# Moving the expert-weight step (gate times GELU, and its spread into the stationary operand) from the scalar engine to the vector engine, with a later softmax slot

A Trainium2 kernel in raw Bass, reviewed for correctness before it was run.

## The reference

~~~python
import math
import jax
import jax.numpy as jnp
from jax import lax
import numpy as np
D_MODEL = 1024
BATCH = 1
SEQ = 512
DEPTH = 2
N_EVEN = (DEPTH + 1) // 2
N_ODD = DEPTH // 2
HGRN_HEADS = 4
HGRN_DK = 128
HGRN_DV = 128
HGRN_QK_WIDTH = HGRN_HEADS * HGRN_DK
HGRN_V_WIDTH = HGRN_HEADS * HGRN_DV
HGRN_CHUNK = 32
S5_WIDTH = D_MODEL // 2
S5_GROUP = 16
S5_GROUPS = S5_WIDTH // S5_GROUP
S5_STATE = 64
EVEN_PROJ = 2 * HGRN_QK_WIDTH + 2 * HGRN_V_WIDTH + S5_WIDTH
EVEN_MIX = HGRN_V_WIDTH + S5_WIDTH
GDN_HEADS = 8
GDN_DK = 128
GDN_DV = 128
GDN_QK = GDN_HEADS * GDN_DK
GDN_V = GDN_HEADS * GDN_DV
GDN_CONV = 4
GDN_CHUNK = 64
ODD_PROJ = 2 * GDN_QK + 2 * GDN_V + 2 * GDN_HEADS
PEER_HEADS = 8
PEER_NKEYS = 128
PEER_EXPERTS = PEER_NKEYS * PEER_NKEYS
PEER_DKEY = 256
PEER_DHALF = PEER_DKEY // 2
PEER_TOPK = 16
PEER_BLOCK = 128
RMS_EPS = 1e-6
L2_EPS = 1e-6
kernel_name = 'hybrid_hgrn2_s5_gdn_peer'
def rmsnorm(x, w):
    x32 = x.astype(jnp.float32)
    y = x32 * lax.rsqrt(jnp.mean(x32 * x32, axis=-1, keepdims=True) + RMS_EPS)
    return (y * w.astype(jnp.float32)).astype(x.dtype)
def l2norm(x):
    return x * lax.rsqrt(jnp.sum(x * x, axis=-1, keepdims=True) + L2_EPS)
def to_chunks(t, c):
    b, s, h, d = t.shape
    return t.reshape(b, s // c, c, h, d).transpose(1, 0, 3, 2, 4)
def from_chunks(t):
    n, b, h, c, d = t.shape
    return t.transpose(1, 0, 3, 2, 4).reshape(b, n * c, h, d)
def scalar_chunks(t, c):
    b, s, h = t.shape
    return t.reshape(b, s // c, c, h).transpose(1, 0, 3, 2)
def hgrn2_mixer(q_raw, f_raw, i_raw, g_raw, lower_bound, gn_w):
    bsz, s, _ = q_raw.shape
    c = HGRN_CHUNK
    hk = (bsz, s, HGRN_HEADS, HGRN_DK)
    hv = (bsz, s, HGRN_HEADS, HGRN_DV)
    lb = lower_bound.astype(jnp.float32).reshape(HGRN_HEADS, HGRN_DK)
    q = jax.nn.silu(q_raw.reshape(hk)) * (HGRN_DK ** -0.5)
    f = lb + (1.0 - lb) * jax.nn.sigmoid(f_raw.reshape(hk))
    qc = to_chunks(q, c)
    kc = to_chunks(1.0 - f, c)
    vc = to_chunks(i_raw.reshape(hv), c)
    cum = jnp.cumsum(to_chunks(jnp.log(f), c), axis=3)
    cum_last = cum[:, :, :, -1:, :]
    q_e = qc * jnp.exp(cum)
    k_e = kc * jnp.exp(-cum)
    k_dec = kc * jnp.exp(cum_last - cum)
    tot = jnp.exp(cum_last[:, :, :, 0, :])
    causal = jnp.tril(jnp.ones((c, c), dtype=bool))
    att = jnp.where(causal, jnp.einsum('nbhtd,nbhsd->nbhts', q_e, k_e), 0.0)
    o_intra = jnp.einsum('nbhts,nbhse->nbhte', att, vc)
    def step(state, inp):
        q_n, k_n, v_n, tot_n = inp
        o_n = jnp.einsum('bhtd,bhde->bhte', q_n, state)
        state = tot_n[..., None] * state + jnp.einsum('bhtd,bhte->bhde', k_n, v_n)
        return state, o_n
    s0 = jnp.zeros((bsz, HGRN_HEADS, HGRN_DK, HGRN_DV), jnp.float32)
    _, o_inter = lax.scan(step, s0, (q_e, k_dec, vc, tot))
    o = from_chunks(o_intra + o_inter)
    o = rmsnorm(o, gn_w) * jax.nn.silu(g_raw.reshape(hv))
    return o.reshape(bsz, s, HGRN_V_WIDTH)
def _complex_affine_combine(e1, e2):
    a1r, a1i, b1r, b1i = e1
    a2r, a2i, b2r, b2i = e2
    ar = a1r * a2r - a1i * a2i
    ai = a1r * a2i + a1i * a2r
    br = a2r * b1r - a2i * b1i + b2r
    bi = a2r * b1i + a2i * b1r + b2i
    return (ar, ai, br, bi)
def s5_mixer(u, a_re, a_im, log_dt, b_re, b_im, c_re, c_im, d_skip, glu_w):
    f32 = jnp.float32
    bsz, s, _ = u.shape
    a_re, a_im, b_re, b_im, c_re, c_im = (t.astype(f32) for t in (a_re, a_im, b_re, b_im, c_re, c_im))
    ug = u.reshape(bsz, s, S5_GROUPS, S5_GROUP)
    dt = jnp.exp(log_dt.astype(f32))[:, None]
    mag = jnp.exp(a_re * dt)
    abar_re = mag * jnp.cos(a_im * dt)
    abar_im = mag * jnp.sin(a_im * dt)
    den = a_re * a_re + a_im * a_im
    coef_re = ((abar_re - 1.0) * a_re + abar_im * a_im) / den
    coef_im = (abar_im * a_re - (abar_re - 1.0) * a_im) / den
    bb_re = coef_re[..., None] * b_re - coef_im[..., None] * b_im
    bb_im = coef_re[..., None] * b_im + coef_im[..., None] * b_re
    bu_re = jnp.einsum('bsgp,gnp->bsgn', ug, bb_re)
    bu_im = jnp.einsum('bsgp,gnp->bsgn', ug, bb_im)
    shape = (1, s, S5_GROUPS, S5_STATE)
    elems = (jnp.broadcast_to(abar_re, shape), jnp.broadcast_to(abar_im, shape), bu_re, bu_im)
    _, _, x_re, x_im = lax.associative_scan(_complex_affine_combine, elems, axis=1)
    y = (jnp.einsum('bsgn,gpn->bsgp', x_re, c_re) - jnp.einsum('bsgn,gpn->bsgp', x_im, c_im)
         + d_skip.astype(f32) * ug)
    y = jax.nn.gelu(y.reshape(bsz, s, S5_WIDTH), approximate=False)
    return y * jax.nn.sigmoid(y @ glu_w.astype(f32))
def gated_deltanet_mixer(qkv_raw, z_raw, beta_raw, a_raw, conv_w, a_log, dt_bias, gn_w):
    f32 = jnp.float32
    bsz, s, ch = qkv_raw.shape
    c = GDN_CHUNK
    qkv = lax.conv_general_dilated(qkv_raw, conv_w.astype(f32)[:, None, :], window_strides=(1,),
                                   padding=[(GDN_CONV - 1, 0)], dimension_numbers=('NWC', 'WIO', 'NWC'),
                                   feature_group_count=ch)
    qkv = jax.nn.silu(qkv)
    q, k, v = jnp.split(qkv, [GDN_QK, 2 * GDN_QK], axis=-1)
    q = l2norm(q.reshape(bsz, s, GDN_HEADS, GDN_DK)) * (GDN_DK ** -0.5)
    k = l2norm(k.reshape(bsz, s, GDN_HEADS, GDN_DK))
    v = v.reshape(bsz, s, GDN_HEADS, GDN_DV)
    beta = jax.nn.sigmoid(beta_raw)
    g = -jnp.exp(a_log.astype(f32)) * jax.nn.softplus(a_raw + dt_bias.astype(f32))
    qc, kc, vc = to_chunks(q, c), to_chunks(k, c), to_chunks(v, c)
    bc = scalar_chunks(beta, c)[..., None]
    decay = jnp.cumsum(scalar_chunks(g, c), axis=-1)
    incl = jnp.tril(jnp.ones((c, c), dtype=bool))
    strict = jnp.tril(jnp.ones((c, c), dtype=bool), -1)
    diff = decay[..., :, None] - decay[..., None, :]
    lmask = jnp.where(incl, jnp.exp(jnp.where(incl, diff, 0.0)), 0.0)
    kb = kc * bc
    a_mat = jnp.where(strict, jnp.einsum('nbhtd,nbhsd->nbhts', kb, kc) * lmask, 0.0)
    eye = jnp.eye(c, dtype=a_mat.dtype)
    t_inv = lax.linalg.triangular_solve(a_mat + eye, jnp.broadcast_to(eye, a_mat.shape),
                                        left_side=True, lower=True)
    value = jnp.einsum('nbhts,nbhse->nbhte', t_inv, vc * bc)
    k_cum = jnp.einsum('nbhts,nbhsd->nbhtd', t_inv, kb * jnp.exp(decay)[..., None])
    attn = jnp.einsum('nbhtd,nbhsd->nbhts', qc, kc) * lmask
    q_dec = qc * jnp.exp(decay)[..., None]
    k_tail = kc * jnp.exp(decay[..., -1:] - decay)[..., None]
    tot = jnp.exp(decay[..., -1])
    def step(state, inp):
        value_n, kcum_n, attn_n, qdec_n, ktail_n, tot_n = inp
        v_new = value_n - jnp.einsum('bhtd,bhde->bhte', kcum_n, state)
        o_n = jnp.einsum('bhtd,bhde->bhte', qdec_n, state) + jnp.einsum('bhts,bhse->bhte', attn_n, v_new)
        state = tot_n[..., None, None] * state + jnp.einsum('bhtd,bhte->bhde', ktail_n, v_new)
        return state, o_n
    s0 = jnp.zeros((bsz, GDN_HEADS, GDN_DK, GDN_DV), f32)
    _, o = lax.scan(step, s0, (value, k_cum, attn, q_dec, k_tail, tot))
    o = from_chunks(o)
    o = rmsnorm(o, gn_w) * jax.nn.silu(z_raw.reshape(bsz, s, GDN_HEADS, GDN_DV))
    return o.reshape(bsz, s, GDN_V)
def peer_ffn(xn, w_q, sub_keys, u_tab, v_tab):
    bsz, s, d = xn.shape
    n_tok = bsz * s
    xt = xn.reshape(n_tok, d)
    q = (xt @ w_q).astype(jnp.float32).reshape(n_tok, PEER_HEADS, 2, PEER_DHALF)
    scores = jnp.einsum('thcd,ckd->thck', q, sub_keys.astype(jnp.float32))
    top_s, top_i = lax.top_k(scores, PEER_TOPK)
    n_cand = PEER_TOPK * PEER_TOPK
    cand_s = (top_s[:, :, 0, :, None] + top_s[:, :, 1, None, :]).reshape(n_tok, PEER_HEADS, n_cand)
    cand_e = (top_i[:, :, 0, :, None] * PEER_NKEYS + top_i[:, :, 1, None, :]).reshape(n_tok, PEER_HEADS, n_cand)
    sel_s, sel_pos = lax.top_k(cand_s, PEER_TOPK)
    expert_id = jnp.take_along_axis(cand_e, sel_pos, axis=-1).reshape(n_tok, PEER_HEADS * PEER_TOPK)
    gate = jax.nn.softmax(sel_s, axis=-1).reshape(n_tok, PEER_HEADS * PEER_TOPK)
    nb = n_tok // PEER_BLOCK
    def block(args):
        xb, eb, gb = args
        act = jax.nn.gelu(jnp.einsum('td,tkd->tk', xb, u_tab[eb]).astype(jnp.float32), approximate=False)
        return jnp.einsum('tk,tkd->td', (gb * act).astype(xb.dtype), v_tab[eb])
    out = lax.map(block, (xt.reshape(nb, PEER_BLOCK, d),
                          expert_id.reshape(nb, PEER_BLOCK, PEER_HEADS * PEER_TOPK),
                          gate.reshape(nb, PEER_BLOCK, PEER_HEADS * PEER_TOPK)))
    return out.reshape(bsz, s, d)
def setup_inputs(seed: int = 0) -> dict:
    key = jax.random.key(seed)
    k = jax.random.split(key, 27)
    f32 = jnp.float32
    def nrm(kk, shape, scale):
        return scale * jax.random.normal(kk, shape, f32)
    state_idx = jnp.arange(S5_STATE, dtype=f32)
    dt_gdn = jnp.exp(jax.random.uniform(k[21], (N_ODD, GDN_HEADS), f32, math.log(1e-3), math.log(1e-1)))
    return {
        'x': nrm(k[0], (BATCH, SEQ, D_MODEL), 1.0),
        'norm_mix_w': 1.0 + nrm(k[1], (DEPTH, D_MODEL), 0.02),
        'norm_ffn_w': 1.0 + nrm(k[2], (DEPTH, D_MODEL), 0.02),
        'norm_out_w': 1.0 + nrm(k[3], (D_MODEL,), 0.02),
        'ev_in_w': nrm(k[4], (N_EVEN, D_MODEL, EVEN_PROJ), D_MODEL ** -0.5),
        'ev_out_w': nrm(k[5], (N_EVEN, EVEN_MIX, D_MODEL), EVEN_MIX ** -0.5),
        'hgrn_lb': nrm(k[6], (N_EVEN + 1, HGRN_QK_WIDTH), 0.1),
        'hgrn_gn_w': 1.0 + nrm(k[7], (N_EVEN, HGRN_DV), 0.02),
        's5_a_re': -0.5 + nrm(k[8], (N_EVEN, S5_GROUPS, S5_STATE), 0.01),
        's5_a_im': jnp.pi * state_idx + nrm(k[9], (N_EVEN, S5_GROUPS, S5_STATE), 0.01),
        's5_log_dt': jax.random.uniform(k[10], (N_EVEN, S5_GROUPS), f32, math.log(1e-3), math.log(1e-1)),
        's5_b_re': nrm(k[11], (N_EVEN, S5_GROUPS, S5_STATE, S5_GROUP), (2 * S5_GROUP) ** -0.5),
        's5_b_im': nrm(k[12], (N_EVEN, S5_GROUPS, S5_STATE, S5_GROUP), (2 * S5_GROUP) ** -0.5),
        's5_c_re': nrm(k[13], (N_EVEN, S5_GROUPS, S5_GROUP, S5_STATE), 0.5),
        's5_c_im': nrm(k[14], (N_EVEN, S5_GROUPS, S5_GROUP, S5_STATE), 0.5),
        's5_d': nrm(k[15], (N_EVEN, S5_GROUPS, S5_GROUP), 1.0),
        's5_glu_w': nrm(k[16], (N_EVEN, S5_WIDTH, S5_WIDTH), S5_WIDTH ** -0.5),
        'od_in_w': nrm(k[17], (N_ODD, D_MODEL, ODD_PROJ), D_MODEL ** -0.5),
        'od_out_w': nrm(k[18], (N_ODD, GDN_V, D_MODEL), GDN_V ** -0.5),
        'gdn_conv_w': nrm(k[19], (N_ODD, GDN_CONV, 2 * GDN_QK + GDN_V), GDN_CONV ** -0.5),
        'gdn_a_log': jnp.log(jax.random.uniform(k[20], (N_ODD, GDN_HEADS), f32, 1.0, 16.0)),
        'gdn_dt_bias': dt_gdn + jnp.log(-jnp.expm1(-dt_gdn)),
        'gdn_gn_w': 1.0 + nrm(k[22], (N_ODD, GDN_DV), 0.02),
        'peer_wq': nrm(k[23], (DEPTH, D_MODEL, PEER_HEADS * PEER_DKEY), D_MODEL ** -0.5),
        'peer_sub_keys': nrm(k[24], (DEPTH, 2, PEER_NKEYS, PEER_DHALF), PEER_DHALF ** -0.5),
        'peer_u': nrm(k[25], (DEPTH, PEER_EXPERTS, D_MODEL), D_MODEL ** -0.5),
        'peer_v': nrm(k[26], (DEPTH, PEER_EXPERTS, D_MODEL), PEER_HEADS ** -0.5),
    }
def reference(x, norm_mix_w, norm_ffn_w, norm_out_w, ev_in_w, ev_out_w, hgrn_lb, hgrn_gn_w,
              s5_a_re, s5_a_im, s5_log_dt, s5_b_re, s5_b_im, s5_c_re, s5_c_im, s5_d, s5_glu_w,
              od_in_w, od_out_w, gdn_conv_w, gdn_a_log, gdn_dt_bias, gdn_gn_w,
              peer_wq, peer_sub_keys, peer_u, peer_v):
    lb_all = jnp.cumsum(jax.nn.softmax(hgrn_lb.astype(jnp.float32), axis=0), axis=0)
    even_splits = [HGRN_QK_WIDTH, 2 * HGRN_QK_WIDTH, 2 * HGRN_QK_WIDTH + HGRN_V_WIDTH,
                   2 * HGRN_QK_WIDTH + 2 * HGRN_V_WIDTH]
    odd_splits = [2 * GDN_QK + GDN_V, 2 * GDN_QK + 2 * GDN_V, 2 * GDN_QK + 2 * GDN_V + GDN_HEADS]
    h = x
    for layer in range(DEPTH):
        j = layer // 2
        hn = rmsnorm(h, norm_mix_w[layer])
        if layer % 2 == 0:
            proj = (hn @ ev_in_w[j]).astype(jnp.float32)
            q_raw, f_raw, i_raw, g_raw, u_raw = jnp.split(proj, even_splits, axis=-1)
            o_a = hgrn2_mixer(q_raw, f_raw, i_raw, g_raw, lb_all[j], hgrn_gn_w[j])
            o_b = s5_mixer(u_raw, s5_a_re[j], s5_a_im[j], s5_log_dt[j], s5_b_re[j], s5_b_im[j],
                           s5_c_re[j], s5_c_im[j], s5_d[j], s5_glu_w[j])
            mixed = jnp.concatenate([o_a, o_b], axis=-1).astype(h.dtype) @ ev_out_w[j]
        else:
            proj = (hn @ od_in_w[j]).astype(jnp.float32)
            qkv_raw, z_raw, beta_raw, a_raw = jnp.split(proj, odd_splits, axis=-1)
            o_c = gated_deltanet_mixer(qkv_raw, z_raw, beta_raw, a_raw, gdn_conv_w[j], gdn_a_log[j],
                                       gdn_dt_bias[j], gdn_gn_w[j])
            mixed = o_c.astype(h.dtype) @ od_out_w[j]
        h = h + mixed
        h = h + peer_ffn(rmsnorm(h, norm_ffn_w[layer]), peer_wq[layer], peer_sub_keys[layer],
                         peer_u[layer], peer_v[layer])
    return rmsnorm(h, norm_out_w)
_drawn_inputs = setup_inputs
def setup_inputs(seed=0):
    import zlib
    import numpy as np
    out = dict(_drawn_inputs(seed))
    spreads = {}
    factors = {}
    for name, (base, spread) in spreads.items():
        noise = np.random.default_rng([zlib.crc32(name.encode()), seed]).standard_normal(out[name].shape)
        drawn = base * np.exp(spread * noise) if base else spread * noise
        out[name] = jnp.asarray(drawn.astype(out[name].dtype))
    for name, factor in factors.items():
        out[name] = (out[name] * factor).astype(out[name].dtype)
    return out
~~~

## The kernel before

This version passed the check below.

Parts that the change does not touch are left out, as marked.

~~~python
import math
from contextlib import ExitStack
import concourse.bass as bass
from concourse import mybir
F32 = mybir.dt.float32
I32 = mybir.dt.int32
U32 = mybir.dt.uint32
ALU = mybir.AluOpType
ACT = mybir.ActivationFunctionType
AX = mybir.AxisListType
P = 128
D = 1024
T = 512
DC = D // P
TT = T // P
HG = 4
HC = 32
NCH = T // HC
ST = 16
GH = 8
PH = 8
NK = 128
TOPK = 16
E = NK * NK
EPS = 1e-6
HGRN_SCALE = 128 ** -0.5
GDN_SCALE = 128 ** -0.5
TWO_PI_HI = 6.28125
TWO_PI_LO = 6.283185307179586 - 6.28125
ROUND = 12582912.0
LOWEST = -3.0e38
NS = 8
NS_LONG = 15
PAIRS = 4
HEADS = PH * TT
GT = 2 * P
ROUNDS = 2 * HEADS
ROUTE_SLOT = 9
NSLOT = 4
SMALL = [("norm_w", 5 * DC), ("s5_are", ST), ("s5_aim", ST), ("s5_ldt", ST), ("s5_d", 4),
         ("lb", 8), ("gn", 2), ("conv", 96), ("ab", 16), ("ba_w", DC * 16), ("keys", 4 * NK)]
SMALL_AT = {}
# ... lines 43 to 46 left out
NSMALL = _at
ARENA = 42888
# ... lines 49 to 68 left out
PROJ = [("u", i) for i in range(4)] + [(hd, j) for hd in range(HG) for j in range(4)]
PROJ_N = {(g, x): 20 * g + n for g in range(2) for n, x in enumerate(sorted(PROJ, key=lambda x: proj_at(g, x)))}
# ... lines 71 to 77 left out
SPREAD = {"even": (1, 8, 1.05), 0: (16 * 17, 16 * 17, 1.0), 1: (16 * 33, 16 * 33, 1.0)}
# ... lines 79 to 94 left out
LONG_FROM = 46 * TOPK
def slot_of(at):
    return at % NS if at < LONG_FROM else (at - LONG_FROM) % NS_LONG
SLOT_BEFORE, SLOT_USE = {}, {}
# ... lines 99 to 135 left out
WROUND = [int(x[0] // TOPK) for x in weight_order()]
WEIGHTS = [x[2:] for x in weight_order()]
WSLOT = {(x[0], x[1]): n for n, x in enumerate(WEIGHTS)}
# ... lines 139 to 151 left out
SIDE = {x: n for n, x in enumerate(side_order())}
SIDE_MM = {}
# ... lines 154 to 167 left out
def trunk(nc, xT, wall, glu_w, s5_b, s5_bt, s5_c, small, uv_tab, out):
    ctx = ExitStack()
    with ctx:
        def sb(name, shape, dt=F32):
            return ctx.enter_context(nc.sbuf_tensor(name, shape, dt))
        def sem(name):
            return ctx.enter_context(nc.semaphore(name))
# ... lines 175 to 189 left out
        xps = [ctx.enter_context(nc.psum_tensor(f"xps{i}", [P, 2, T], F32)) for i in range(2)]
        ps = [xps[i // 2][:, i % 2, :] for i in range(4)]
        ps += [ctx.enter_context(nc.psum_tensor(f"ps{i}", [P, T], F32)) for i in range(4, 8)]
# ... lines 193 to 299 left out
        lowm = mask32
        wdiag = scr[:, 0, 0:GT].rearrange("p (b j c) -> p b j c", b=PAIRS, j=2)
        cand = scr[:, 1, GT:T]
        hot2 = scr[:, 2, 0:GT].rearrange("p (a b) -> p a b", a=TOPK)
# ... lines 304 to 308 left out
        trt, nrt = rt[:, 0:GT], rt[:, GT:T]
        swap, place = sel[:, 0:P], sel[:, P:P + 32]
        in_block = sel[:, P + 32:P + 36].rearrange("p (h j) -> p h j", h=2).unsqueeze(2).to_broadcast([P, 2, TOPK, 2])
        na = cols[:, 16:24]
        dec_c, beta_c, kbe_c, tail_c, tot_c, g_c, gt0, gt1 = (
# ... lines 314 to 320 left out
        def tl(j):
            return slice(P * j, P * j + P)
        def own_tokens(gi):
            return slice(GT * (gi % 2), GT * (gi % 2) + GT)
        def rcol(i, n, dt=F32):
            return cols[:, i:i + n].bitcast(dt) if dt is not F32 else cols[:, i:i + n]
        top_v = rcol(64, 32).rearrange("p (c k) -> p c k", c=2)
        top_i = rcol(96, 32, U32).rearrange("p (c k) -> p c k", c=2)
        top_f = rcol(128, 32).rearrange("p (c k) -> p c k", c=2)
        sel_v, sel_p = rcol(160, TOPK), rcol(176, TOPK, U32)
        sel_a, sel_b = rcol(192, TOPK, U32), rcol(208, TOPK, U32)
        pos_a, pos_b = rcol(224, TOPK), rcol(240, TOPK)
        exp_a, exp_b = rcol(256, TOPK), rcol(272, TOPK)
        soft_e, soft_m, soft_s = rcol(288, TOPK), rcol(304, 1), rcol(305, 1)
        ids = [rcol(320 + 16 * i, TOPK, U32) for i in range(2)]
        gate = [rcol(352 + 16 * i, TOPK) for i in range(2)]
        dots = [rcol(384 + 16 * i, TOPK) for i in range(2)]
        gelu = [rcol(416 + 16 * i, TOPK) for i in range(2)]
        def score_at(t, q):
            return 2 + q if t % 2 else q % 2
        def in_blocks(x):
            return x.unsqueeze(1).unsqueeze(3).to_broadcast([P, 2, TOPK, 2])
        s = {n: sem(n) for n in (
            "z_loaded", "z_mm", "ba_mm", "beta_ready", "a_abs", "a_ln", "gcol_ready", "dec_mm", "cols_exp",
            "scale_cols", "tail_exp", "raw_ready", "conv_done", "l2_sq", "l2_sum", "l2_root", "l2_done", "v_ready",
            "z_done", "bc_mm", "kb_ready", "gq_exp", "qd_ready", "msk_mm", "lm_exp", "kk_mm", "negA_ready",
            "eye_ready", "ktr_mm", "kt_ready", "vtr_mm", "vb_ready", "qk_mm", "att_ready", "x_mm", "xs_copied",
            "y_mm", "wt_done", "wt_act", "kc_mm", "kc_ready", "vn_mm", "vn_ready", "gds_mm", "gs_ready", "go_done",
            "g_sq", "g_sum", "g_root", "mix1_ready", "out_added", "hsq_ready", "hsum", "h_root", "xn_ready",
            "first_w", "first_mm", "xn_first", "q_first",
            "q_mm", "m_mm", "o_mm", "side_mm", "side_done", "na_ready",
            "ids_found", "ids_mm", "gate_found",
            "soft_in", "soft_exp", "ids_ready", "dot_done", "v_free", "w_ready",
            "y_copied", "tile_root",
            "tile_normed", "small_loaded", "bc_loaded", "glu_loaded", "out_stored",
            "const_pool", "masks_built", "sq_ready", "sum_ready", "root_ready", "hm_ready", "e_mm", "u_ready",
            "dve_own", "act_own", "pool_own", "s5_theta", "s5_trig_exp", "s5_ctab", "s5_bu", "s5_xy",
            "s5_pr", "s5_y", "ab_ready", "ab_tr", "baw_ready", "k0_mm", "k0_ready", "s5_ysum", "s5_gelu", "s5_glu", "s5_sig", "mixu_ready",
            "lb_ready", "hg_f", "hg_q", "hg_ln", "hg_cum", "hg_exp", "hg_qk", "hg_kd", "hg_v", "hg_g",
            "hg_att", "hg_attm", "hg_tr", "hg_trc", "hg_ds", "hg_st", "hg_o", "hg_sq", "hg_sum",
            "hg_root", "mixh_ready")}
        x_loaded = [sem(f"x_loaded{g}") for g in range(2)]
        arrived = [sem(f"arrived{i}") for i in range(NS_LONG)]
        w_arrived = [sem(f"w_arrived{i}") for i in range(NSLOT)]
        block = ctx.enter_context(nc.Block())
        def s5t(i, w):
            return tab_t[:, i, 0:ST * w].rearrange("p (a b) -> p a b", a=ST)
        @block.sync
        def _(sp):
            sp.dma_start(consts[:, :], small).then_inc(s["small_loaded"], 16)
            sp.dma_start(h[:, :, own_tokens(0)], xT[:, :, own_tokens(0)]).then_inc(x_loaded[0], 16)
            def load(n):
                if n >= NSLOT:
                    before = WEIGHTS[n - NSLOT]
                    sp.wait_ge(s[before[0]], before[1] + 1)
                sp.dma_start(wring[:, n % NSLOT, :, :], wall[WEIGHTS[n][2]]).then_inc(w_arrived[n % NSLOT], 16)
            for n in range(NSLOT):
                load(n)
            sp.dma_start(bw, s5_b).then_inc(s["bc_loaded"], 16)
            sp.dma_start(bT, s5_bt).then_inc(s["bc_loaded"], 16)
# ... lines 381 to 395 left out
            def load_z(chunks):
                for c in chunks:
                    sp.dma_start(z_w[c], wall[68 + c]).then_inc(s["z_loaded"], 16)
            for r in range(ROUNDS + 1):
                if r == 26:
                    sp.wait_ge(s["qk_mm"], 4)
# ... lines 402 to 422 left out
        def _(pool):
# ... lines 424 to 440 left out
            def gather(g, k):
                at = g * TOPK + k
                if k == 0:
                    pool.wait_ge(s["ids_ready"], g + 1)
                    if g == 0:
                        pool.wait_ge(s["first_mm"], 4)
                if at == LONG_FROM:
                    pool.wait_ge(s["xn_ready"], 4)
                if SLOT_BEFORE[at] is not None:
                    pool.wait_ge(s["v_free"], SLOT_BEFORE[at] // 2 * 2 + 2)
                pool.indirect_dma_start(
                    out=whole_row(at), out_offset=None, in_=uv_tab,
# ... lines 453 to 464 left out
        def _(pe):
# ... lines 466 to 474 left out
            def second_norm():
                pe.wait_ge(s["u_ready"], 4)
                norm_sum(1)
                yield 0
            def weights(stream, count, half, o, rhs, first=True):
                n = WSLOT[stream, count]
                if half == 0:
# ... lines 482 to 516 left out
            def across(g):
                pe.wait_ge(s["ids_found"], g + 1)
                if g:
                    pe.wait_ge(s["ids_ready"], g)
                    pe.wait_ge(s["gate_found"], g)
                for e in range(4):
                    mm = pe.matmul(ps[6][32 * e:32 * e + 32, 0:2 * TOPK], place,
# ... lines 524 to 526 left out
            def values(g, b):
                at = g * TOPK + 2 * b
                pe.wait_ge(s["w_ready"], 8 * g + b + 1)
                if b == 0 and g and g % PH == 0:
                    pe.wait_ge(s["y_copied"], g // PH)
                for half in range(2):
                    for j in range(2):
# ... lines 534 to 537 left out
                        if half:
                            mm.then_inc(s["v_free"], 1)
            def finish(t, i):
                side_free(("hy", t, i))
# ... lines 542 to 1031 left out
            rows = {rows_at(t, i): (t, i) for t in range(1, 2 * TT) for i in range(8)}
            for r in range(ROUNDS + 1):
                done = r // PH - 1 if r % PH == 0 and r else None
                for x in range(2 * TOPK):
                    k = x / 2
                    if k == 1 and r:
                        values(r - 1, 7)
                    if r < ROUNDS and k > 1 and k % 2 == 1:
                        values(r, int(k) // 2 - 1)
                    now = TOPK * r + k
# ... lines 1042 to 1048 left out
                    if k in (2.5, 3, 4.5) and done is not None:
                        finish(done, (2.5, 3, 4.5).index(k))
                    if k == 6.5 and r + 1 < ROUNDS:
                        across(r + 1)
                    for part in paced:
                        part.upto(TOPK * r + k)
        @block.scalar
        def _(act):
# ... lines 1057 to 1062 left out
            def norm_root(g):
                act.wait_ge(s["sum_ready"], g + 1)
                root = (trt, nrt)[g]
                own.link(act.activation(root, ps[(2, 6)[g]][:, 0:GT], ACT.Ln, bias=eps_col))
                act.activation(root, root, ACT.Exp, scale=-0.5).then_inc(s["root_ready"], 1)
            def second_norm():
                act.wait_ge(s["mixh_ready"], 1)
# ... lines 1070 to 1085 left out
            def mark(ins):
                own.k += 1
                ins.then_inc(own.sem, 1)
            def settled():
                act.wait_ge(own.sem, own.base + own.k)
            def query(gi, q):
                act.wait_ge(s["q_mm"], (PH * gi + q) * 2 + 2)
                act.activation(pq, side[:, :].rearrange("p (c t) -> p c t", c=2), ACT.Copy).then_inc(s["side_done"], 1)
            def scores(gi, q):
                act.wait_ge(s["side_mm"], SIDE_MM["sc", gi, q])
                if q > 1:
                    act.wait_ge(s["ids_ready"], 2 * PH * gi + q - 1)
                elif gi:
                    act.wait_ge(s["ids_ready"], 2 * PH * (gi - 1) + PH + q + 1)
                for t in range(2):
                    m = act.activation(sc[:, score_at(t, q), :], side[:, GT * t:GT * t + GT], ACT.Copy)
                m.then_inc(s["side_done"], 1)
            def to_rows(t, i):
                act.wait_ge(s["side_mm"], SIDE_MM["x", t, i])
                if t:
                    act.wait_ge(s["dot_done"], PH * TOPK * t - TOPK + 8 * (i // 4) + 7 + i // 2 % 2)
                act.activation(xrep[:, i // 2, T * (i % 2):T * (i % 2) + T], side[:, :],
                               ACT.Copy).then_inc(s["side_done"], 1)
            def soft(g):
                act.wait_ge(s["soft_in"], g + 1)
                act.activation(soft_e, sel_v, ACT.Exp, bias=soft_m, accum_out=soft_s).then_inc(s["soft_exp"], 1)
            def gelus(g, b):
                two = range(2 * b, 2 * b + 2)
                act.wait_ge(s["dot_done"], g * TOPK + 2 * b + 2)
                mark(act.activation(gelu[g % 2][:, 2 * b:2 * b + 2], dots[g % 2][:, 2 * b:2 * b + 2], ACT.Gelu))
                if b == 0:
                    act.wait_ge(s["gate_found"], g + 1)
                settled()
                for n in two:
                    m = act.activation(gelu[g % 2][:, n:n + 1], gelu[g % 2][:, n:n + 1], ACT.Copy,
                                       scale=gate[g % 2][:, n:n + 1])
                mark(m)
                if 8 * g + b >= PAIRS:
                    act.wait_ge(s["v_free"], 2 * (8 * g + b - PAIRS) + 2)
                settled()
                for n in two:
                    m = act.activation(wdiag[:, b % PAIRS, n % 2, :], place, ACT.Copy, scale=gelu[g % 2][:, n:n + 1])
                m.then_inc(s["w_ready"], 1)
            def y_rows(t):
                act.wait_ge(s["v_free"], (t + 1) * PH * TOPK)
                if t > TT:
                    act.wait_ge(s["out_stored"], 16 * (t - TT))
                for i in range(2):
                    m = act.activation(ycur[:, T * i:T * i + T], ps[4 + i][:, :], ACT.Copy)
                m.then_inc(s["y_copied"], 1)
            def finish(t, i):
                act.wait_ge(s["side_mm"], SIDE_MM["hy", t, i])
                if i < 2:
                    src = side[:, :].rearrange("p (k t) -> p k t", k=4)
                    act.activation(h[:, 4 * i:4 * i + 4, tl(t % TT)], src, ACT.Copy)
                    act.activation(ysq[:, 4 * i:4 * i + 4, :], src, ACT.Square).then_inc(s["side_done"], 1)
                else:
                    if t >= 2:
                        act.wait_ge(s["tile_normed"], (1, 1, 2, 2, 3, 4)[t - 2])
                    root = trt[:, tl(t % 2)]
                    act.activation(root, side[:, 0:P], ACT.Ln, bias=eps_col).then_inc(s["side_done"], 1)
                    act.wait_ge(s["side_done"], SIDE["hy", t, i] + 1)
                    act.activation(root, root, ACT.Exp, scale=-0.5).then_inc(s["tile_root"], 1)
            def decay_rate():
                act.activation(na, small_in("ab")[:, 0:GH], ACT.Exp).then_inc(s["s5_trig_exp"], 1)
            def u_rows(g):
                for i in range(4):
                    yield proj_at(g, ("u", i)) - proj_at(g, ("u", 0)) + 3
                    act.wait_ge(s["e_mm"], PROJ_N[g, ("u", i)] + 1)
                    act.activation(uT[:, i, :], u_bank(g, i), ACT.Copy).then_inc(s["u_ready"], 1)
            def pair_weights():
                for i in range(2):
                    act.wait_ge(s["ab_tr"], i + 1)
                    act.activation(baw[:, i], ps[(2, 7)[i]][:, :].rearrange("p (q t) -> p q t", q=4),
                                   ACT.Copy).then_inc(s["baw_ready"], 1)
                yield 0
            def head_in(g, hd):
                n = 4 * g + hd
                b0, b1 = head_banks(g, hd)
                lo = slice(0, GT)
                yield 3.5
                act.wait_ge(s["e_mm"], PROJ_N[g, (hd, 0)] + 1)
# ... lines 1168 to 1170 left out
                act.wait_ge(s["lb_ready"], 1)
                act.activation(head_key(g, hd), head_kd(g, hd), ACT.Identity, scale=noml[:, hd:hd + 1],
                               bias=oml[:, hd:hd + 1])
                act.activation(head_cum(g, hd), head_kd(g, hd), ACT.Ln, scale=oml[:, hd:hd + 1],
                               bias=lbv[:, hd:hd + 1]).then_inc(s["hg_ln"], 1)
                yield 6.5
# ... lines 1177 to 1179 left out
                act.wait_ge(s["e_mm"], PROJ_N[g, (hd, 2)] + 1)
                act.activation(head_v(g, hd), b0[:, lo], ACT.Copy).then_inc(s["hg_v"], 1)
                yield 12.5
                act.wait_ge(s["e_mm"], PROJ_N[g, (hd, 3)] + 1)
                act.activation(head_gate(g, hd), b1[:, lo], ACT.Silu).then_inc(s["hg_g"], 1)
            def head(g, hd):
                n = 4 * g + hd
                b0, b1 = head_banks(g, hd)
                cum, kd = head_cum(g, hd), head_kd(g, hd)
                lo = slice(0, GT)
                yield 2
                act.wait_ge(s["hg_cum"], n + 1)
                act.activation(head_att(g, hd), cum, ACT.Exp)
                act.activation(head_ke(g, hd), cum, ACT.Exp, scale=-1.0).then_inc(s["hg_exp"], 1)
                act.activation(kd, kd, ACT.Exp)
                act.activation(totH[:, hd, :], cum.rearrange("p (c l) -> p c l", l=HC)[:, :, HC - 1],
                               ACT.Exp).then_inc(s["hg_exp"], 1)
                yield 9
                act.wait_ge(s["hg_tr"], n + 1)
                act.activation(head_buf(g, hd, 4, 2 * GT), b1[:, :], ACT.Copy).then_inc(s["hg_trc"], 1)
                yield 15
                act.wait_ge(s["hg_o"], n + 1)
# ... lines 1202 to 1205 left out
                own.link(act.activation(root, b1[:, lo], ACT.Ln, bias=eps_col))
                act.activation(root, root, ACT.Exp, scale=-0.5).then_inc(s["hg_root"], 1)
            def first_glu():
                act.wait_ge(s["s5_ysum"], 3)
                act.activation(uT[:, 0:3, :], uT[:, 0:3, :], ACT.Gelu).then_inc(s["s5_gelu"], 1)
                yield 12.5
                act.wait_ge(s["s5_ysum"], 4)
                act.activation(uT[:, 3, :], uT[:, 3, :], ACT.Gelu).then_inc(s["s5_gelu"], 1)
                for i in range(2):
                    yield 14 + i
# ... lines 1216 to 1218 left out
            def first_norm(t):
# ... lines 1220 to 1225 left out
                own.link(act.activation(nrt[:, tl(t)], ps[(3, 5)[t]][:, 0:P], ACT.Ln, bias=eps_col))
                act.activation(nrt[:, tl(t)], nrt[:, tl(t)], ACT.Exp, scale=-0.5).then_inc(s["h_root"], 1)
            def first_query(hd):
                act.wait_ge(s["q_first"], hd + 1)
                act.activation(pq[:, :, 0:P], side[:, :].rearrange("p (c t) -> p c t", c=2)[:, :, 0:P],
                               ACT.Copy).then_inc(s["side_done"], 1)
            def first_scores(hd):
                act.wait_ge(s["side_mm"], SIDE_MM["sc", 0, -1 - hd])
                act.activation(sc[:, hd, :], side[:, 0:GT], ACT.Copy).then_inc(s["side_done"], 1)
            def two_heads():
                act.wait_ge(s["q_mm"], 4)
                act.activation(pq, side[:, :].rearrange("p (c t) -> p c t", c=2), ACT.Copy).then_inc(s["side_done"], 1)
                yield 1.5
                act.wait_ge(s["side_mm"], SIDE_MM["sc", 0, 0])
                act.activation(sc[:, 2:4, :], side[:, :].rearrange("p (g k) -> p g k", g=2),
                               ACT.Copy).then_inc(s["side_done"], 1)
            def glu(g):
                act.wait_ge(s["s5_ysum"], 8)
                act.activation(uT, uT, ACT.Gelu).then_inc(s["s5_gelu"], 1)
                for i in range(2):
                    yield 2.5 + i
# ... lines 1247 to 1267 left out
            def front(m, p):
                n, step = 4 * m + p, front_step(p)
                for i in range(3):
# ... lines 1271 to 1296 left out
                    own.link(act.activation(raw[i][:, 0:T], ps[i][:, :], ACT.Ln, bias=eps_col))
                    act.activation(raw[i][:, 0:T], raw[i][:, 0:T], ACT.Exp, scale=-0.5).then_inc(s["l2_root"], 1)
            def z_in(m):
                for i in range(4):
# ... lines 1301 to 1310 left out
            def back(m, p):
# ... lines 1312 to 1325 left out
                own.link(mm)
                act.activation(lmT, lmT, ACT.Exp, scale=-1.0).then_inc(s["lm_exp"], 1)
                yield 4
                act.wait_ge(s["ktr_mm"], n + 1)
# ... lines 1330 to 1340 left out
                for j in range(4):
                    mm = act.activation(vb[:, tl(j)], ps[0][:, tl(j)], ACT.Copy,
                                        scale=beta_c[:, j % 2, hd[j]:hd[j] + 1])
                mm.then_inc(s["vb_ready"], 1)
                for l in range(1, 7):
                    yield 7.5 + 3 * (l - 1)
                    act.wait_ge(s["x_mm"], 7 * n + l + 1)
                    act.activation(xs, ps[2][:, :], ACT.Copy).then_inc(s["xs_copied"], 1)
                    if l == 5:
                        yield 8.5 + 3 * (l - 1)
                        act.wait_ge(s["y_mm"], 6 * n + l)
                        for lo in (0, 64):
                            a, b = slice(lo, lo + 32), slice(lo + 32, lo + 64)
                            act.activation(tiles4(inv)[b, :, a], tiles4(ps[3][:, :])[b, :, a], ACT.Copy)
                            mm = act.activation(tiles4(invT)[a, :, b], tiles4(ps[2][:, :])[a, :, b], ACT.Copy)
                        mm.then_inc(s["wt_act"], 1)
                    if l == 6:
                        yield 8.5 + 3 * (l - 1)
                        act.wait_ge(s["y_mm"], 6 * n + l)
                        act.activation(tiles4(invT)[0:64, :, 64:P], tiles4(ps[2][:, :])[0:64, :, 64:P],
                                       ACT.Copy).then_inc(s["wt_act"], 1)
                yield 26
                act.wait_ge(s["kc_mm"], n + 1)
                act.activation(kbT, ps[3][:, :], ACT.Copy, scale=-1.0).then_inc(s["kc_ready"], 1)
                for t in range(2):
                    if t or m:
                        yield (29 if t else 26) + m
                    act.wait_ge(s["vn_mm"], 2 * n + t + 1)
                    act.activation(vnew, heads2(ps[2][:, 0:GT]), ACT.Copy).then_inc(s["vn_ready"], 1)
                yield 30.5 + m / 2
                act.wait_ge(s["go_done"], n + 1)
# ... lines 1372 to 1374 left out
                own.link(act.activation(xs, ps[2][:, :], ACT.Ln, bias=eps_col))
                act.activation(xs, xs, ACT.Exp, scale=-0.5).then_inc(s["g_root"], 1)
            def out_rows(gi):
                z = out_step(gi)
# ... lines 1379 to 1385 left out
                own.link(act.activation(nrt, ps[2][:, 0:GT], ACT.Ln, bias=eps_col))
                act.activation(nrt, nrt, ACT.Exp, scale=-0.5).then_inc(s["h_root"], 1)
            paced = [Paced(proj_at(g, ("u", 0)), u_rows(g), g_slot(g)) for g in range(2)]
            paced += [Paced(-147, pair_weights()), Paced(-112, second_norm())]
# ... lines 1390 to 1396 left out
            paced += [Paced(out_at(gi), out_rows(gi), out_slot(gi)) for gi in range(1, 4)]
            for x in range(-360, 0):
                for part in paced:
                    part.upto(x / 2)
            first_norm(0)
            first_query(0)
            first_scores(0)
            first_query(1)
            for i in range(2):
                to_rows(0, i)
            soft(0)
            first_scores(1)
            for i in range(2, 8):
                to_rows(0, i)
            first_norm(1)
            queries = {query_at(gi, q): (gi, q) for gi in range(4) for q in range(PH) if gi or q > 1}
            rows = {rows_at(t, i): (t, i) for t in range(1, 2 * TT) for i in range(8)}
            for r in range(ROUNDS + 1):
                done = r // PH - 1 if r % PH == 0 and r else None
                for x in range(2 * TOPK):
                    k = x / 2
                    if k == 0 and r:
                        gelus(r - 1, 7)
                    if r < ROUNDS and k >= 2 and k % 2 == 0:
                        gelus(r, int(k) // 2 - 1)
                    if k == 1 and done is not None:
                        y_rows(done)
                    if k == 3 and r + 1 < ROUNDS:
                        soft(r + 1)
                    now = TOPK * r + k
                    if now - 3.5 in queries:
                        query(*queries[now - 3.5])
                    if now - 5 in queries:
                        scores(*queries[now - 5])
                    if now - 0.5 in rows:
                        to_rows(*rows[now - 0.5])
                    if k in (3, 3.5, 5) and done is not None:
                        finish(done, (3, 3.5, 5).index(k))
                    if r == 14 and k == 2:
                        decay_rate()
                    for part in paced:
                        part.upto(TOPK * r + k)
        @block.vector
        def _(dve):
            own = Chain(dve, s["dve_own"])
            link = own.link
            tt, ts = dve.tensor_tensor, dve.tensor_scalar
            stt = dve.scalar_tensor_tensor
            dve.memset(eps_col, EPS)
            link(dve.memset(m32, 1.0))
            dve.wait_ge(s["const_pool"], 1)
            row = scr[:, 0, 0:P].bitcast(U32)
            col = scr[:, 0, P:2 * P].bitcast(U32)
            xr = scr[:, 0, 2 * P:3 * P].bitcast(U32)
            sh = scr[:, 0, 3 * P:4 * P].bitcast(U32)
# ... lines 1452 to 1487 left out
            dve.tensor_reduce(sel[:, P + 32:P + 36], ident[:, :].rearrange("p (j c) -> p j c", j=4), AX.X, ALU.add)
            link(dve.tensor_reduce(place, ident[:, :].rearrange("p (j c) -> p c j", j=4), AX.X, ALU.add))
            dve.wait_ge(s["s5_trig_exp"], 3)
            link(tt(lbm, le[:, 0], le[:, 1], ALU.add))
# ... lines 1492 to 1710 left out
            def route(g):
# ... lines 1712 to 1731 left out
                mark(tt(cand.rearrange("p (a b) -> p a b", a=TOPK),
                        top_v[:, 0, :].unsqueeze(2).to_broadcast([P, TOPK, TOPK]),
                        top_v[:, 1, :].unsqueeze(1).to_broadcast([P, TOPK, TOPK]), ALU.add))
                yield
                settled()
# ... lines 1737 to 1745 left out
                settled()
                dve.max(sel_v[:, 8:16], cand).then_inc(s["soft_in"], 1)
                yield
                dve.wait_ge(s["soft_in"], g + 1)
                mark(dve.max_index(sel_p[:, 8:16], sel_v[:, 8:16], cand))
                yield
# ... lines 1752 to 1761 left out
                for at, pos, _, _ in both:
                    m = tt(at, pos.unsqueeze(2).to_broadcast([P, TOPK, TOPK]),
                           iota16[:, :].unsqueeze(1).to_broadcast([P, TOPK, TOPK]), ALU.is_equal)
                mark(m)
                yield
                settled()
                for at, _, _, c in both:
                    m = tt(at, at, top_f[:, c, :].unsqueeze(1).to_broadcast([P, TOPK, TOPK]), ALU.mult)
                mark(m)
                yield
                settled()
                for at, _, dst, _ in both:
                    m = dve.tensor_reduce(dst, at, AX.X, ALU.add)
                mark(m)
                yield
                settled()
                mark(stt(exp_a, exp_a, float(NK), exp_b, ALU.mult, ALU.add))
                yield
                settled()
                tt(mine[:, 0:2], in_blocks(exp_a), in_block, ALU.mult)
                dve.wait_ge(s["soft_exp"], g + 1)
                mark(dve.reciprocal(soft_s, soft_s))
                settled()
                mark(ts(soft_e, soft_e, soft_s, None, ALU.mult))
                settled()
                tt(mine[:, 2:4], in_blocks(soft_e), in_block, ALU.mult).then_inc(s["ids_found"], 1)
            def across(g):
                dve.wait_ge(s["ids_mm"], g + 1)
                ts(ids[g % 2], ps[6][:, 0:TOPK], float(g // HEADS * E), None, ALU.add).then_inc(s["ids_ready"], 1)
                dve.tensor_copy(gate[g % 2], ps[6][:, TOPK:2 * TOPK]).then_inc(s["gate_found"], 1)
            def dot(g, k):
                at = g * TOPK + k
                if g % PH == 0 and k % 8 < 2:
                    dve.wait_ge(s["side_done"], SIDE["x", g // PH, 2 * block_of(k) + 1] + 1)
                dve.wait_ge(arrived[slot_of(at)], 16 * SLOT_USE[at])
                u = pair_row(at, 0)
                dve.tensor_tensor_reduce(u, u, xrep[:, block_of(k), :], 1.0, 0.0, ALU.mult, ALU.add,
                                         dots[g % 2][:, k:k + 1]).then_inc(s["dot_done"], 1)
            def tile_done(t):
                yield 6
                dve.wait_ge(s["tile_root"], t + 1)
                if t < TT:
                    m, n, root, src, dst = t // 2, 2, trt, h[:, :, own_tokens(t // 2)], hm
                    if m:
                        dve.wait_ge(s["z_mm"], 8)
                else:
                    n, root, src, dst = 4, trt[:, tl(t % 2)], h[:, :, tl(t % TT)], ysq
                for i in range(4):
                    m = norm_apply(n, root, src, dst, (2 * i, 2 * i + 1))
                    if i < 3:
                        yield 7 + i
                m.then_inc(s["tile_normed"], 1)
            def masks():
                at = [zT[:, i // 2, P * (i % 2):P * (i % 2) + P] for i in range(7)]
                row, col, xr, sh = (x.bitcast(U32) for x in at[0:4])
                up, dn, shf = at[4:7]
                dve.wait_ge(s["const_pool"], 3)
                tt(up, row, col, ALU.is_lt)
                mark(tt(xr, row, col, ALU.bitwise_xor))
                yield 1
                tt(dn, row, col, ALU.is_gt)
                dve.memset(tails, 0.0)
                mark(ts(lowm[:, :], maskc[:, :], -1.0, 1.0e30, ALU.add, ALU.mult))
                for l in range(7):
                    yield 2 + 3 * l
                    settled()
# ... lines 1828 to 1842 left out
            def gates_in(m):
                yield 12
                dve.wait_ge(s["beta_ready"], m + 1)
                a_in = ps[2][:, 0:32].rearrange("p (t x) -> p t x", t=2)[:, :, GH:2 * GH]
                mark(tt(gt0, a_in, small_in("ab")[:, GH:2 * GH].unsqueeze(1).to_broadcast([P, 2, GH]), ALU.add))
                settled()
                stt(gt1, gt0, -1.0, gt0, ALU.mult, ALU.max).then_inc(s["a_abs"], 1)
# ... lines 1850 to 1855 left out
                settled()
                tt(g_c, gt0, na.unsqueeze(1).to_broadcast([P, 2, GH]), ALU.mult).then_inc(s["gcol_ready"], 1)
                yield 16.5
                dve.wait_ge(s["cols_exp"], m + 1)
# ... lines 1860 to 1953 left out
                    if i < 3:
                        yield 8 * z + 7.5 + i
                mm.then_inc(s["xn_ready"], 1)
            paced = [Paced(state_at(g, 0), states(g), g_slot(g)) for g in range(2)]
            paced += [Paced(head_at(g, hd), head(g, hd), g_slot(g)) for g in range(2) for hd in range(HG)]
            paced += [Paced(mixed_at(g), glu(g), g_slot(g)) for g in range(2)]
            paced += [Paced(14 * TOPK + 2, masks())]
            paced += [Paced(TOPK * (PH * t + 8), tile_done(t)) for t in (1, 3, 4, 5, 6)]
            paced += [Paced(first_at(m), gates_in(m), spread(m)) for m in range(2)]
            paced += [Paced(z_at(m, 0), z_in(m), spread(m)) for m in range(1)]
            paced += [Paced(back_at(m, p), back(m, p), spread(m)) for m in range(2) for p in range(4)]
            paced += [Paced(front_at(m, p), front(m, p), spread(m)) for m in range(2) for p in range(4)]
            paced += [Paced(out_at(gi), out_rows(gi), out_slot(gi)) for gi in range(1, 4)]
            for x in range(-360, 0):
                for part in paced:
                    part.upto(x / 2)
            first_added(0)
            first_apply(0)
            for _ in route(0):
                pass
            across(0)
            first_added(1)
            nxt = route(1)
            for _ in range(6):
                next(nxt)
            for r in range(ROUNDS + 1):
                for k in range(TOPK):
                    if r < ROUNDS:
                        dot(r, k)
                    if r == 0 and k == 0:
                        first_apply(1)
                    for part in paced:
                        part.upto(TOPK * r + k)
                    if k == 5:
                        for _ in nxt:
                            pass
                    if k == (14 if r == 0 else 11 if r % PH == 0 else ROUTE_SLOT):
                        nxt = route(r + 2) if r + 2 < ROUNDS else iter(())
                    next(nxt, None)
                    if k % 2 == 0:
                        next(nxt, None)
                    if r + 1 < ROUNDS and k == 7:
                        across(r + 1)
                    for part in paced:
                        part.upto(TOPK * r + k + 0.5)
            for _ in tile_done(2 * TT - 1):
                pass
def host_layout(i):
    import numpy as np
    f = {k: np.asarray(v) for k, v in i.items()}
    def chunks(w):
        k, n = w.shape
        return w.reshape(k // P, P, n // P, P).transpose(2, 1, 0, 3)
    def rows(w, c):
        return np.moveaxis(w.reshape((c, P) + w.shape[1:]), 0, 1)
# ... lines 2009 to 2023 left out
    ab = np.tile(np.concatenate([f["gdn_a_log"][0], f["gdn_dt_bias"][0]]), (P, 1))
# ... lines 2025 to 2043 left out
def kernel(**inputs):
# ... lines 2045 to 2049 left out
    args = [nc.dram_tensor(n, a.shape, mybir.dt.from_np(a.dtype), kind="ExternalInput").ap()
            for n, a in arrays.items()]
    out = nc.dram_tensor("out", (P, DC, T), F32, kind="ExternalOutput").ap()
# ... lines 2053 to 2057 left out
~~~

## The change

The scalar engine spent several tiny ACTIVATEs and two self-waits on every pair of experts. It now does only the GELU of a pair and signals `gelu_ready`. The vector engine multiplies the pair by its gates and builds both 32-column blocks of `wdiag` with one broadcast multiply, then raises `w_ready` for TensorE. The softmax exponential moves from slot 3 to slot 4.5, to fit the closer coupling of the two engines.

~~~diff
--- before.py
+++ after.py
@@ -349,9 +349,9 @@
             "g_sq", "g_sum", "g_root", "mix1_ready", "out_added", "hsq_ready", "hsum", "h_root", "xn_ready",
             "first_w", "first_mm", "xn_first", "q_first",
             "q_mm", "m_mm", "o_mm", "side_mm", "side_done", "na_ready",
             "ids_found", "ids_mm", "gate_found",
-            "soft_in", "soft_exp", "ids_ready", "dot_done", "v_free", "w_ready",
+            "soft_in", "soft_exp", "ids_ready", "dot_done", "v_free", "gelu_ready", "w_ready",
             "y_copied", "tile_root",
             "tile_normed", "small_loaded", "bc_loaded", "glu_loaded", "out_stored",
             "const_pool", "masks_built", "sq_ready", "sum_ready", "root_ready", "hm_ready", "e_mm", "u_ready",
             "dve_own", "act_own", "pool_own", "s5_theta", "s5_trig_exp", "s5_ctab", "s5_bu", "s5_xy",
@@ -1109,24 +1109,11 @@
             def soft(g):
                 act.wait_ge(s["soft_in"], g + 1)
                 act.activation(soft_e, sel_v, ACT.Exp, bias=soft_m, accum_out=soft_s).then_inc(s["soft_exp"], 1)
             def gelus(g, b):
-                two = range(2 * b, 2 * b + 2)
+                two = slice(2 * b, 2 * b + 2)
                 act.wait_ge(s["dot_done"], g * TOPK + 2 * b + 2)
-                mark(act.activation(gelu[g % 2][:, 2 * b:2 * b + 2], dots[g % 2][:, 2 * b:2 * b + 2], ACT.Gelu))
-                if b == 0:
-                    act.wait_ge(s["gate_found"], g + 1)
-                settled()
-                for n in two:
-                    m = act.activation(gelu[g % 2][:, n:n + 1], gelu[g % 2][:, n:n + 1], ACT.Copy,
-                                       scale=gate[g % 2][:, n:n + 1])
-                mark(m)
-                if 8 * g + b >= PAIRS:
-                    act.wait_ge(s["v_free"], 2 * (8 * g + b - PAIRS) + 2)
-                settled()
-                for n in two:
-                    m = act.activation(wdiag[:, b % PAIRS, n % 2, :], place, ACT.Copy, scale=gelu[g % 2][:, n:n + 1])
-                m.then_inc(s["w_ready"], 1)
+                act.activation(gelu[g % 2][:, two], dots[g % 2][:, two], ACT.Gelu).then_inc(s["gelu_ready"], 1)
             def y_rows(t):
                 act.wait_ge(s["v_free"], (t + 1) * PH * TOPK)
                 if t > TT:
                     act.wait_ge(s["out_stored"], 16 * (t - TT))
@@ -1420,9 +1407,9 @@
                     if r < ROUNDS and k >= 2 and k % 2 == 0:
                         gelus(r, int(k) // 2 - 1)
                     if k == 1 and done is not None:
                         y_rows(done)
-                    if k == 3 and r + 1 < ROUNDS:
+                    if k == 4.5 and r + 1 < ROUNDS:
                         soft(r + 1)
                     now = TOPK * r + k
                     if now - 3.5 in queries:
                         query(*queries[now - 3.5])
@@ -1796,8 +1783,17 @@
                 dve.wait_ge(arrived[slot_of(at)], 16 * SLOT_USE[at])
                 u = pair_row(at, 0)
                 dve.tensor_tensor_reduce(u, u, xrep[:, block_of(k), :], 1.0, 0.0, ALU.mult, ALU.add,
                                          dots[g % 2][:, k:k + 1]).then_inc(s["dot_done"], 1)
+            def weights(g, b):
+                two = slice(2 * b, 2 * b + 2)
+                dve.wait_ge(s["gelu_ready"], 8 * g + b + 1)
+                mark(tt(gelu[g % 2][:, two], gelu[g % 2][:, two], gate[g % 2][:, two], ALU.mult))
+                if 8 * g + b >= PAIRS:
+                    dve.wait_ge(s["v_free"], 2 * (8 * g + b - PAIRS) + 2)
+                settled()
+                tt(wdiag[:, b % PAIRS, :, :], place.unsqueeze(1).to_broadcast([P, 2, 32]),
+                   gelu[g % 2][:, two].unsqueeze(2).to_broadcast([P, 2, 32]), ALU.mult).then_inc(s["w_ready"], 1)
             def tile_done(t):
                 yield 6
                 dve.wait_ge(s["tile_root"], t + 1)
                 if t < TT:
@@ -1977,8 +1973,12 @@
             for _ in range(6):
                 next(nxt)
             for r in range(ROUNDS + 1):
                 for k in range(TOPK):
+                    if r and k == 0:
+                        weights(r - 1, 7)
+                    if r < ROUNDS and k >= 2 and k % 2 == 0:
+                        weights(r, k // 2 - 1)
                     if r < ROUNDS:
                         dot(r, k)
                     if r == 0 and k == 0:
                         first_apply(1)
~~~

## The check

The check is the build for the chip, then a run in the instruction-level simulator with its race detector on. The run must end, and the outputs must be finite and agree with the reference within bounds. The ways it can end:

A. it passes
B. a data race: two accesses to the same memory (SBUF, PSUM or DRAM) that nothing orders, a PSUM bank conflict among them
C. a semaphore race: a wait that different increments can meet, or an increment or clear that is not ordered with a wait and can change what the wait sees
D. deadlock or hang: instructions wait on each other for ever, whether the build finds the cycle, the simulator stops, or the run times out
E. NaN or inf turns up in an output or on the way
F. wrong values: finite, but they differ from the reference by more than the check allows
G. a read of memory that was never written or still holds another tile's data, or an access out of bounds
H. the build refuses the kernel: no space, an operand or instruction that the hardware rules do not allow, or a check of the builder such as low-precision accumulation
I. the chip stops the program with an error

## The review, before the run

**Counts.** `gelus` and `weights` run under the same conditions: pairs 0 to 6 at k = 2, 4, …, 14 and pair 7 at k = 0 of the next round. Round 64 keeps only the trailing pair 7. Each gives one increment per pair, so `gelu_ready >= 8g+b+1` and PE's `w_ready >= 8g+b+1` match over all 512 pairs. Each semaphore has one producer. About 152 semaphores are visible, below the 256 on the core, of which some are reserved.

**`wdiag`.** It is written by DVE and read by PE in `values`. DVE waits `v_free >= 2*(8g+b-PAIRS)+2`. PE adds two per pair on its second half, so the block from four pairs back is free. Older uses of that scratch stay ordered, because DVE now follows ACT's old program point through `gelu_ready`.

**`gelu`.** ACT rewrites buffer g%2 in round g+2 after `dot_done` of that round. That dot follows `weights(g, b)` in DVE order. Read after write is covered by `gelu_ready`. The in-place product is read by the next instruction only after `mark` and `settled()`.

**`gate`.** The ACT wait on `gate_found` is gone; writer and reader are now both DVE. The Trainium skill's VectorE page says the drain alone does not make a same-engine read-after-write safe. Here `weights(g,0)` waits for `gelu_ready`, which waits for `dot(g,1)`, issued after `across(g)`, so a semaphore path covers the copy. The overwrite by `across(g)` at k = 7 of round g-1 follows `weights(g-2,7)` at k = 0.

**`dots`.** The rewrite two rounds later follows a DVE wait on `gelu_ready` for the earlier read.

**Lost transitive order on ACT.** ACT no longer waits on `v_free` or on its own marks in `gelus`. It still learns PE progress through `dot_done`, about one pair later. The visible Ln/Exp pairs use `own.link` or a `side_done` self-wait, and `y_rows`, `to_rows` and `scores` carry their own waits. Hidden ACT code could have leaned on the old `settled()`, but the visible style is explicit.

**Deadlock, the main risk.** DVE at even k now waits for ACT's slot k, hence for every ACT item up to k-0.5. A cycle needs one of those items to wait on a DVE step at k or later.
- `soft(r+1)` at the old slot 3 was such a risk. A route started at slot 11 or 14 may issue `soft_in` only at k = 4 or 5, while `weights(r,1)` at k = 4 would wait behind it. At 4.5 it sits after `gelus(r,1)` and before `gelus(r,2)`, and DVE drains the route at k = 5, ahead of `weights` at k = 6.
- Opposite direction: the route waits for `soft_exp` in its last segment. To reach 4.5, ACT needs no dot later than `dot(r,3)`. A route started at slot 9 has run about 18 segments after k = 4 and 15 after k = 2. Eight segments are visible and the hidden top-k parts must add several, so that wait should not come before k = 4.
- `y_rows` at ACT 1 needs `values(r-1,7)` at PE 1, which needs `weights(r-1,7)` at DVE 0.
- `finish` at 3, 3.5, 5 precedes `tile_done` at DVE 6.
- `across` needs PE 6.5, which needs `weights(r,1)` at k = 4.
- `v_free` for pair n-4 sits seven slots back on PE.
- Gathers with an eight-slot ring need a pair whose `weights` was issued several slots earlier.

**Shapes and operands.** The output is [P,2,32]; `place` broadcasts over j and `gelu` over c, giving the old values with n%2 = j. All operands are fp32 in SBUF from partition 0. Numerics are the same products.

**Least trusted.** The hidden slots (`rows_at`, `query_at` and the paced ACT generators) against DVE's new stop at every even k. Apart from the wait for `soft_exp`, the visible pacing places consumers at or after producers.

A 0.70, B 0.08, C 0.02, D 0.14, E 0.01, F 0.02, G 0.01, H 0.02, I 0.00

Forecast: A

## The result

The version passed the check. It also gave the right result on a Trainium2 chip.

## An earlier try

An earlier version of this change deadlocked:

~~~text
DeadlockException: Deadlock detected!
simulate(): machine quiescent with 29 timeline(s) still parked — deadlock:
  core 0 I-13501: parked on DeviceAcquire { device: Engine { engine: Activation, component: WAIT_STAGE }, role: OTHER, parts: DeviceParts { mask: 65535, mode: 0 } }
  core 0 I-13501: parked on SemWait { wait: SyncWait { sync_type: semaphore, id: 168, ant_name: Some("soft_in"), wait_mode: sem_ge_imm, wait_value: Some(3), wait_reg: None }, receive_overhead_ns: 8 }
  core 0 I-13503: parked on DeviceAcquire { device: Engine { engine: Activation, component: WAIT_STAGE }, role: OTHER, parts: DeviceParts { mask: 65535, mode: 0 } }
  core 0 I-13505: parked on DeviceAcquire { device: Engine { engine: Activation, component: WAIT_STAGE }, role: OTHER, parts: DeviceParts { mask: 65535, mode: 0 } }
  core 0 I-13507: parked on DeviceAcquire { device: Engine { engine: Activation, component: WAIT_STAGE }, role: OTHER, parts: DeviceParts { mask: 65535, mode: 0 } }
  core 0 I-13509: parked on DeviceAcquire { device: Engine { engine: Activation, component: WAIT_STAGE }, role: OTHER, parts: DeviceParts { mask: 65535, mode: 0 } }
[cut]
~~~

From that version to this one:

~~~diff
--- before.py
+++ after.py
@@ -1402,19 +1402,19 @@
                 done = r // PH - 1 if r % PH == 0 and r else None
                 for x in range(2 * TOPK):
                     k = x / 2
                     if k == 0 and r:
                         gelus(r - 1, 7)
                     if r < ROUNDS and k >= 2 and k % 2 == 0:
                         gelus(r, int(k) // 2 - 1)
                     if k == 1 and done is not None:
                         y_rows(done)
-                    if k == 3 and r + 1 < ROUNDS:
+                    if k == 4.5 and r + 1 < ROUNDS:
                         soft(r + 1)
                     now = TOPK * r + k
                     if now - 3.5 in queries:
                         query(*queries[now - 3.5])
                     if now - 5 in queries:
                         scores(*queries[now - 5])
                     if now - 0.5 in rows:
                         to_rows(*rows[now - 0.5])
                     if k in (3, 3.5, 5) and done is not None:
~~~

## Which parts matter

Each of these was run through the same check:

- the change without its part at lines 1113 to 1128 (from `two = range(2 * b, 2 * b + 2)`) of the kernel before: deadlocked ("DeadlockException: Deadlock detected! / simulate(): machine quiescent with 64 timeline(s) still parked — deadlock: /   core 0 I-119: parked on SemWait { wait: SyncWait { sync_type: semaphore, id: 159, ant_name: Some("q_mm"), wait_mode: sem_ge_imm, wait_value: Some(4), wait_reg: None }, receive_overhead_ns: 0 }")

## Why

The riskiest place is the new mutual wait between two in-order engines. Each pair now goes DVE `dot`, ACT `gelus`, DVE `weights`, so at each even k where `weights` runs DVE waits for ACT's code up to that slot.

**The softmax slot.** The earlier try differs only in `if k == 3` against `if k == 4.5`. Its ACT stood on `soft_in` with value 3. Since `soft(g)` waits for `g + 1`, this is `soft(2)`, in round r = 1.

Place the two sides in code order. On ACT at r = 1, `soft(2)` at slot 3 comes before `gelus(1, 1)` at slot 4. On DVE, `weights(1, 1)` stands at the head of k = 4, before that slot's route steps and before the drain `for _ in nxt` at k = 5. It waits `gelu_ready >= 10`, which `gelus(1, 1)` must raise. If `soft_in` for g = 2 is still unissued there, each side waits for code behind the other.

The counts fit. `route(2)` starts at r = 0, k = 14. It takes 2 steps there, 1 at k = 15, then 2, 1, 2, 1 at k = 0 to 3 of round 1: 9 steps before `weights(1, 1)`. `route(1)` has 6 steps before the loop and 6 more by k = 3: 12. The try passed `soft(1)` and stopped at `soft(2)`, so `soft_in` falls in step 10, 11 or 12. Routes started at slot 11 or 9 have 13 or 16 steps by then, so round 1 is the only short one.

With slot 4.5, `gelus(1, 1)` comes first and needs only dots 0 to 3. DVE passes k = 4 and drains the route at k = 5, before `weights(1, 2)` at k = 6.

**The opposite wait.** The route's last step waits for `soft_exp`, so it must not come before `dot(r, 3)`, which ACT needs to reach 4.5. The printed code has at least six steps from the `soft_in` step to the last one, so the last is step 16 or later. The earliest-started route, from slot 9, has made 15 steps after k = 2. Its 16th comes at k = 3, after `dot(r, 3)`. A later slot for `soft`, behind `gelus(r, 2)`, would also need `dot(r, 5)`. That dot stands before the drain at k = 5, so the drain itself would not close a cycle, but a last step at k = 3 or 4 (steps 16 to 18 of a route from slot 9) would. The left-out lines hide which holds, and no later slot was run.

**The two halves belong together.** With the old `gelus` kept, nothing printed raises `gelu_ready`. DVE would stop at `weights(0, 0)`, and ACT's next `gelus(0, 1)` needs `dot(0, 3)` behind it. That run deadlocked; its printed line shows a `q_mm` wait, not this one.

**Data.** `wdiag` is reused after `dve.wait_ge(s["v_free"], 2 * (8 * g + b - PAIRS) + 2)`; PE reaches pair n−4 seven slots before `weights` of pair n. `gate[g % 2]` is overwritten by `across(g)` at k = 7, after `weights(g-2, 7)` at k = 0 of that round. The in-place product is followed by `mark` and `settled()` before the spread reads it; leaving these out was not run. Broadcasting `place` over the pair and `gelu` over 32 columns gives the old blocks.

**Not settled.** The parked list is cut, so DVE's position in the earlier try is inferred from code order. The exact step of `soft_in` is only bounded, by the earlier try, and the left-out ACT parts rest on the passing run.

## On a chip

By the Trainium skill's VectorE page, a same-engine read-after-write without a semaphore can read stale data on silicon, so the product-then-spread step calls for a wait; in the code `settled()` stands between them. The run reported on a Trainium2 chip gave the right result; nothing shown says whether the change is faster.

## The review in hindsight

The forecast was right. The deciding step was the deadlock section's bullet on `soft(r+1)`: "At 4.5 it sits after `gelus(r,1)` and before `gelus(r,2)`, and DVE drains the route at k = 5". The earlier try confirms that the old slot 3 was the danger.

One point that the earlier try, which the review did not have, narrows: "A route started at slot 11 or 14 may issue `soft_in` only at k = 4 or 5". Counting steps gives 13 by k = 3 for slot 11 and 9 for slot 14, and the earlier try puts `soft_in` at step 12 or before, so only the slot-14 start in round 0 was short.

For the opposite wait, "should not come before k = 4" is not settled by the printed code. The last step may be step 16, at k = 3, which still follows `dot(r, 3)`.

## What to carry to other kernels

When work moves between two in-order engines and adds a wait in each direction, list both programs slot by slot and check that no item ahead of a producer waits for something behind its consumer. Count the startup and odd rounds separately: here one route that started late deadlocked the earlier try. Check the wait in the other direction too, since moving an item later can strand the engine that needs its result. Move producer and consumer of a new semaphore together; keeping the old producer deadlocked.
